# A change to a kernel

A Trainium2 kernel in raw Bass. Each change is traced through the code before it is run; then its result is given, and at the end why.

## The inputs

From the reference program:

~~~python
D_MODEL = 1024
BATCH = 1
SEQ = 256
DEPTH = 1
HEAD_DIM = 64
SWA_HEADS = 8
SWA_KV_HEADS = 2
SWA_WINDOW = 128
SWA_BLOCK = 128
MOBA_HEADS = 8
MOBA_BLOCK = 256
MOBA_TOPK = 3
MOBA_Q_CHUNK = 16
N_EXPERTS = 64
TOP_K = 8
N_GROUPS = 8
TOPK_GROUPS = 4
EXPERT_FF = 256
SHARED_FF = 256
ROUTED_SCALE = 2.5
DISPATCH_BLOCK = 128
DEEPNORM_ALPHA = (2.0 * DEPTH) ** 0.25
DEEPNORM_BETA = (8.0 * DEPTH) ** -0.25
LN_EPS = 1e-5
NEG_INF = -1e30
SWA_Q_W = SWA_HEADS * HEAD_DIM
SWA_KV_W = SWA_KV_HEADS * HEAD_DIM
MOBA_W = MOBA_HEADS * HEAD_DIM
IN_COLS = SWA_Q_W + 2 * SWA_KV_W + 3 * MOBA_W + 2 * D_MODEL
kernel_name = "hybrid_swa_moba_gated_moe_deepnorm"
F32 = jnp.float32
_drawn_inputs = setup_inputs
def setup_inputs(seed: int = 0) -> dict:
    key = jax.random.key(seed)
    ks = jax.random.split(key, 18)
    D, L, E, F = D_MODEL, DEPTH, N_EXPERTS, EXPERT_FF
    nrm = jax.random.normal
    col_scale = np.ones((IN_COLS,), np.float32)
    va0 = SWA_Q_W + SWA_KV_W
    col_scale[va0:va0 + SWA_KV_W] = DEEPNORM_BETA
    vb0 = SWA_Q_W + 2 * SWA_KV_W + 2 * MOBA_W
    col_scale[vb0:vb0 + MOBA_W] = DEEPNORM_BETA
    return {
        "x": nrm(ks[0], (BATCH, SEQ, D), F32),
        "w_in": nrm(ks[1], (L, D, IN_COLS), F32) * (D ** -0.5) * jnp.asarray(col_scale),
        "swa_sinks": nrm(ks[2], (L, SWA_HEADS), F32) * 0.5,
        "w_branch_swa": nrm(ks[3], (L, SWA_Q_W, D), F32) * (SWA_Q_W ** -0.5) * DEEPNORM_BETA,
        "w_branch_moba": nrm(ks[4], (L, MOBA_W, D), F32) * (MOBA_W ** -0.5) * DEEPNORM_BETA,
        "w_out": nrm(ks[5], (L, D, D), F32) * (D ** -0.5) * DEEPNORM_BETA,
        "ln1_g": 1.0 + 0.05 * nrm(ks[6], (L, D), F32),
        "ln1_b": 0.02 * nrm(ks[7], (L, D), F32),
        "w_router": nrm(ks[8], (L, D, E), F32) * (D ** -0.5),
        "router_bias": 0.01 * nrm(ks[9], (L, E), F32),
        "w_exp_gate": nrm(ks[10], (L, E, D, F), F32) * (D ** -0.5) * DEEPNORM_BETA,
        "w_exp_up": nrm(ks[11], (L, E, D, F), F32) * (D ** -0.5) * DEEPNORM_BETA,
        "w_exp_down": nrm(ks[12], (L, E, F, D), F32) * (F ** -0.5) * DEEPNORM_BETA,
        "w_sh_gate": nrm(ks[13], (L, D, SHARED_FF), F32) * (D ** -0.5) * DEEPNORM_BETA,
        "w_sh_up": nrm(ks[14], (L, D, SHARED_FF), F32) * (D ** -0.5) * DEEPNORM_BETA,
        "w_sh_down": nrm(ks[15], (L, SHARED_FF, D), F32) * (SHARED_FF ** -0.5) * DEEPNORM_BETA,
        "ln2_g": 1.0 + 0.05 * nrm(ks[16], (L, D), F32),
        "ln2_b": 0.02 * nrm(ks[17], (L, D), F32),
    }
def setup_inputs(seed=0):
    import zlib
    import numpy as np
    out = dict(_drawn_inputs(seed))
    spreads = {}
    factors = {'swa_sinks': 8.0, 'router_bias': 2.677, 'ln2_b': 2.881}
    for name, (base, spread) in spreads.items():
        noise = np.random.default_rng([zlib.crc32(name.encode()), seed]).standard_normal(out[name].shape)
        drawn = base * np.exp(spread * noise) if base else spread * noise
        out[name] = __import__('jax').numpy.asarray(drawn.astype(out[name].dtype))
    for name, factor in factors.items():
        out[name] = (out[name] * factor).astype(out[name].dtype)
    return out
~~~

## The kernel

This version passes the check below. Parts that the changes do not touch are left out, as marked.

~~~python
from contextlib import ExitStack
import concourse.bass as bass
from concourse import mybir
F32 = mybir.dt.float32
F32R = mybir.dt.float32r
BF16 = mybir.dt.bfloat16
I32 = mybir.dt.int32
ALU = mybir.AluOpType
ACT = mybir.ActivationFunctionType
AX_X = mybir.AxisListType.X
P = 128
SEQ = 256
TILES = SEQ // P
D = 1024
KC = D // P
HEAD_DIM = 64
SWA_HEADS = 8
MOBA_HEADS = 8
N_EXPERTS = 64
# ... lines 20 to 25 left out
LN_EPS = 1e-5
NEG_INF = -1e30
BIG = 3e38
# ... lines 29 to 34 stand in the diff
W_UP = KC * FF
W_DOWN = 2 * KC * FF
SLOTS = 64
PAIRS = N_EXPERTS // 2
ROUNDS = SEQ // SLOTS
# ... lines 40 to 45 stand in the diff
ATT_SCALE = HEAD_DIM ** -0.5
QKV_UNITS = 16
GATE_UNITS = 2 * D // P
# ... lines 49 to 58 left out
def block_program(nc, x, w_in, swa_sinks, w_branch_swa, w_branch_moba, w_out, ln1_g, ln1_b, w_router, router_bias,
                  w_exp_gate, w_exp_up, w_exp_down, w_sh_gate, w_sh_up, w_sh_down, ln2_g, ln2_b, out):
    with ExitStack() as ctx:
        def sem(name):
            return ctx.enter_context(nc.semaphore(name))
# ... lines 64 to 70 stand in the diff
        def at(name, offset, shape, dt=F32):
            n = mybir.dt.size(dt)
            for s in shape:
                n *= s
            assert sbuf_base + 4 * offset + n <= sbuf_end, name
            return nc.alloc_sbuf_tensor_at(name, [P, *shape], dt, offset=sbuf_base + 4 * offset)
        ring = at("ring", ring_at, [RING, SLOT])
        h_sb = at("h_sb", h_at, [TILES, D])
        ident = at("ident", const_at, [P])
        before = at("before", const_at + 128, [P], BF16)
# ... lines 81 to 86 stand in the diff
        q_moba = at("q_moba", work_at + 1024, [4, SEQ])
        k_swa = at("k_swa", work_at + 2048, [SEQ])[:, :]
        v_swa = at("v_swa", work_at + 2304, [TILES, P])[:, :, :]
        k_moba = at("k_moba", work_at + 2560, [4, SEQ])
        v_moba = at("v_moba", work_at + 3584, [TILES, 512])
        prob = at("prob", work_at + 4608, [2, 2, 384])
        hT = at("hT", work_at + 6144, [KC, SEQ])
        dist_swa = at("dist_swa", work_at + 8192, [384])
        dist_moba = at("dist_moba", work_at + 8576, [384])
        ln1_gb = at("ln1_gb", work_at + 2560, [2, D])
        sh_silu = at("sh_silu", work_at + 3072, [2, SEQ])
        sh_hidT = at("sh_hidT", work_at + 3584, [2, SEQ])
# ... lines 99 to 109 left out
        def piece(base, at, shape):
            n = 1
            for s in shape:
                n *= s
            v = base[:, at:at + n]
            if len(shape) == 2:
                v = v.rearrange("p (a b) -> p a b", b=shape[1])
            if len(shape) == 3:
                v = v.rearrange("p (a b c) -> p a b c", b=shape[1], c=shape[2])
            return v
# ... lines 120 to 140 left out
        masked = piece(tables, 768, (TILES, N_EXPERTS))
        expert_top = piece(tables, 896, (TILES, 8))
        expert_marked = piece(tables, 912, (TILES, N_EXPERTS))
        weight_sum = piece(tables, 1040, (TILES, 1))
        weight_inv = piece(tables, 1042, (TILES, 1))
# ... lines 146 to 167 stand in the diff
        ln1_in, ln2_in = sem("ln1_in"), sem("ln2_in")
# ... lines 169 to 175 stand in the diff
        scores_done, biased_done, max_done, exp_done = sem("scores_done"), sem("biased_done"), sem("max_done"), sem("exp_done")
# ... lines 177 to 183 stand in the diff
        shared_gu, shared_silu, shared_hid, shared_done = sem("shared_gu"), sem("shared_silu"), sem("shared_hid"), sem("shared_done")
        choose_ready, choose_w_ready = sem("choose_ready"), sem("choose_w_ready")
        gather_lo, gather_hi, xg_lo, xg_hi = sem("gather_lo"), sem("gather_hi"), sem("xg_lo"), sem("xg_hi")
        gate_up_done, silu_done, hid_ready = sem("gate_up_done"), sem("silu_done"), sem("hid_ready")
        turned, turned_ready = sem("turned"), sem("turned_ready")
        down_lo, down_hi, y_top_ready, y_ready = sem("down_lo"), sem("down_hi"), sem("y_top_ready"), sem("y_ready")
        choice_ready, part_ready, rem_ready = sem("choice_ready"), sem("part_ready"), sem("rem_ready")
        moe_done, round_ready = sem("moe_done"), sem("round_ready")
        R_LO, R_HI, R_GU, R_T = bank[0], bank[1], bank[2], bank[3]
        acc = [bank[4], bank[5], bank[6], bank[7]]
        w_out_bank = [bank[0], bank[1], bank[6], bank[7]]
        def static_zero(*counts):
            return all(isinstance(c, int) for c in counts) and sum(counts) == 0
# ... lines 197 to 202 left out
        def slot_down(s):
            return ring[:, s, W_DOWN:SLOT].rearrange("p (c n) -> p c n", c=FF // P)
        def chunk_view(c):
            w = min(CHUNK, IN_COLS - c * CHUNK)
            return ring[:, c, 0:KC * w].rearrange("p (k n) -> p k n", k=KC), w
        block = ctx.enter_context(nc.Block())
        PER_ROUND = [len(range(s, PAIRS, UNROLL)) for s in range(UNROLL)]
        def unit_outputs():
# ... lines 211 to 222 stand in the diff
                    res.append((k_moba[:, u - 10, :], b[:, 0:SEQ]))
                else:
                    res.append((v_moba[:, u - 14, :], b[:, :]))
# ... lines 226 to 244 stand in the diff
                sp.dma_start(b0[64 * i:64 * i + 64], w_branch_swa[0, 256 * i:256 * i + 256].rearrange("(c p) n -> p c n", p=64)).then_inc(branch_in[0], 16)
            sp.wait_ge(proj_done, 12)
            sp.dma_start(ring[:, 1, 0:4 * D].rearrange("p (c n) -> p c n", c=4),
                         w_branch_moba[0].rearrange("(c p) n -> p c n", p=P)).then_inc(branch_in[1], 16)
            w_out_v = w_out[0].rearrange("(k p) n -> p k n", p=P)
            sp.wait_ge(proj_done, QKV_UNITS)
            sp.dma_start(ring[:, 2, :].rearrange("p (k n) -> p k n", k=6), w_out_v[:, 0:6]).then_inc(w_out_in[0], 16)
            sp.wait_ge(proj_done, QKV_UNITS + 6)
            sp.dma_start(ring[:, 3, 0:2 * D].rearrange("p (k n) -> p k n", k=2), w_out_v[:, 6:8]).then_inc(w_out_in[1], 16)
            sp.wait_ge(proj_done, QKV_UNITS + 12)
            sp.dma_start(slot_gate(4), w_sh_gate[0].rearrange("(k p) f -> p k f", p=P)).then_inc(shared_in, 16)
            sp.dma_start(slot_up(4), w_sh_up[0].rearrange("(k p) f -> p k f", p=P)).then_inc(shared_in, 16)
            sp.dma_start(slot_down(4), w_sh_down[0].rearrange("(c p) n -> p c n", p=P)).then_inc(shared_in, 16)
            sp.wait_ge(att_ready, HEAD_PAIRS)
            sp.wait_ge(proj_done, UNITS)
            for i, v in enumerate((ln1_g, ln1_b)):
                sp.dma_start(ln1_gb[:, i, :], v[0:1, :].partition_broadcast(P)).then_inc(ln1_in, 16)
            load_expert(5, 5)
            sp.wait_ge(branch_done, KC)
            for e in (0, 1):
                load_expert(e, e)
# ... lines 266 to 273 stand in the diff
                    for j in range(UNROLL):
                        load_pair(it * UNROLL + j, j, rnd)
                for q in range(LOADS_PEELED + turns * UNROLL, PAIRS):
                    load_pair(q, q % UNROLL, rnd)
            load_rest(0)
            sp.wait_ge(over_ready, 1)
            more = sp.value_load(over[0:1, 0:1], min_val=0, max_val=1)
            with sp.If(more == 1):
                with sp.Fori(1, ROUNDS) as rnd:
                    sp.wait_ge(down_hi, rnd * PAIRS)
                    for q in range(LOADS_PEELED):
                        for i in range(2):
                            load_expert(2 * q + i, 2 * q + i)
                    load_rest(rnd)
                sp.wait_ge(down_hi, ROUNDS * PAIRS)
            sp.wait_ge(down_hi, PAIRS - 2)
# ... lines 290 to 296 stand in the diff
        def _(pool):
            n = 0
# ... lines 299 to 306 stand in the diff
            for dist in (dist_swa, dist_moba):
                step(pool.iota(dist[:, 0:256], [[1, 256]], base=-P, channel_multiplier=-1, allow_small_or_imprecise_dtypes=True))
                step(pool.iota(dist[:, 256:384], [[1, P]], base=0, channel_multiplier=-1, allow_small_or_imprecise_dtypes=True))
# ... lines 310 to 317 left out
                                    base=0, pattern=[[1, P]], channel_multiplier=-1))
            pool.iota(place_ids[:, :], [[1, SLOTS]], base=1, channel_multiplier=0,
                      allow_small_or_imprecise_dtypes=True).then_inc(const_ready, 1)
# ... lines 321 to 330 stand in the diff
                    pool.wait_ge(part_ready, 2)
                    pool.tensor_tensor(h_part[2][:, :, :], h_rem, h_part[1][:, :, :], ALU.subtract).then_inc(part_ready, 1)
        @block.scalar
# ... lines 334 to 339 stand in the diff
                act.activation(hT[:, 0:4, t * P:(t + 1) * P], bank[4 + 2 * t][:, :].rearrange("p (k n) -> p k n", k=4),
                               ACT.Copy).then_inc(xT_act, 1)
            units = unit_outputs()
            for u in range(0, QKV_UNITS, 2):
                act.wait_ge(proj_done, u + 1)
                act.activation(units[u][0], units[u][1], ACT.Copy).then_inc(proj_act, 1)
            act.wait_ge(sinks_in, 16)
            for pr in range(HEAD_PAIRS):
# ... lines 348 to 358 left out
                for g in (2 * pr, 2 * pr + 1):
                    act.wait_ge(proj_done, QKV_UNITS + g + 1)
                    act.activation(gates[:, g, :], bank[g % 2][:, 0:SEQ], ACT.Exp, scale=-1.0).then_inc(proj_act, 1)
                for h in range(2):
                    act.wait_ge(prob_turned, 2 * pr + h + 1)
# ... lines 364 to 383 stand in the diff
                           ACT.Exp, scale=-1.0).then_inc(logit_exp, 1)
            act.wait_ge(rem_ready, 1)
            act.activation(h_part[1][:, :, :], h_rem, ACT.Copy).then_inc(part_ready, 1)
            for c in range(2):
                act.wait_ge(shared_gu, c + 1)
                act.activation(sh_silu[:, c, :], bank[4 + 2 * c][:, 0:SEQ], ACT.Silu).then_inc(shared_silu, 1)
            def take_lo(n, rnd):
                act.wait_ge(gather_lo, rnd * PAIRS + n + 1)
                act.activation(xg[:, 0:4, :], R_LO[:, :].rearrange("p (k n) -> p k n", k=4), ACT.Copy).then_inc(xg_lo, 1)
            def take_turned(p, j, rnd, what):
# ... lines 394 to 396 left out
                if "choice" in what:
                    if not static_zero(p + 1, rnd):
                        act.wait_ge(choice_ready, rnd * PAIRS + p + 1)
                    last = act.activation(choice_wT[:, :], R_T[:, 256:512], ACT.Copy, accum_out=place_weight[(j + 1) % UNROLL])
                last.then_inc(turned_ready, 1)
            def pair(p, j, rnd, last):
                act.wait_ge(gate_up_done, rnd * PAIRS + p + 1)
# ... lines 404 to 409 stand in the diff
                for half, (b, done) in enumerate(((R_LO, down_lo), (R_HI, down_hi))):
                    act.wait_ge(done, rnd * PAIRS + p + 1)
                    act.activation(y_top[:, 512 * half:512 * half + 512], b[:, :], ACT.Copy).then_inc(y_top_ready, 1)
            def all_pairs(rnd):
# ... lines 414 to 416 left out
                with act.Fori(0, (PAIRS - 2) // UNROLL) as it:
                    for i in range(UNROLL):
                        pair(it * UNROLL + (1 + i), (1 + i) % UNROLL, rnd, False)
                pair(PAIRS - 1, (PAIRS - 1) % UNROLL, rnd, True)
            all_pairs(0)
            more = act.value_load(over[0:1, 0:1], min_val=0, max_val=1)
# ... lines 423 to 429 stand in the diff
            def step(ins):
                nonlocal n
                n += 1
                ins.then_inc(dve_step, 1)
                dve.wait_ge(dve_step, n)
            for t in range(TILES):
                dve.wait_ge(x_turned, 2 * t + 2)
                dve.tensor_copy(hT[:, 4:8, t * P:(t + 1) * P],
                                bank[5 + 2 * t][:, :].rearrange("p (k n) -> p k n", k=4)).then_inc(xT_dve, 1)
# ... lines 439 to 444 left out
            dve.wait_ge(const_ready, 2)
            def take_att(pr):
                att = q_swa[:, pr, :] if pr < SWA_PAIRS else q_moba[:, pr - SWA_PAIRS, :]
                dve.wait_ge(pv_done, pr + 1)
                dve.tensor_copy(att, bank[4][:, 0:SEQ]).then_inc(att_ready, 1)
            parts = (slice(0, 256), slice(256, 384))
            for pr in range(HEAD_PAIRS):
                dist = dist_swa if pr < SWA_PAIRS else dist_moba
                for h, (slope, head) in enumerate(heads_of(pr)):
# ... lines 454 to 458 left out
                    dve.scalar_tensor_tensor(out=p_ap, in0=dist[:, :], scalar=SLOPES[slope] / ATT_SCALE,
                                             in1=bank[2 + h][:, 0:384], op0=ALU.mult, op1=ALU.add).then_inc(biased_done, 1)
# ... lines 461 to 464 left out
                    if pr < SWA_PAIRS:
                        dve.tensor_scalar(neg_max[:, i, :], row_max[:, i, :], sinks8[:, head:head + 1], -ATT_SCALE,
                                          ALU.max, ALU.mult).then_inc(max_done, 1)
                    else:
                        dve.tensor_scalar(neg_max[:, i, :], row_max[:, i, :], -ATT_SCALE, None, ALU.mult).then_inc(max_done, 1)
                if pr >= 1:
                    take_att(pr - 1)
                for h in range(2):
                    i = 2 * pr + h
                    dve.wait_ge(exp_done, i + 1)
                    if pr < SWA_PAIRS:
                        step(dve.tensor_tensor(row_sum[:, i, :], row_sum[:, i, :], sink_exp[:, i, :], ALU.add))
                    step(dve.reciprocal(inv_sum[:, i, :], row_sum[:, i, :]))
                    for part, cols in enumerate(parts):
# ... lines 479 to 489 stand in the diff
                    g = gates[:, KC * b + j, :]
# ... lines 491 to 498 stand in the diff
                                                        in1=banks[2 * t + half][:, :], op0=ALU.mult, op1=ALU.add)
                    step(last)
                    for half in range(2):
# ... lines 502 to 526 stand in the diff
            dve.wait_ge(bias_in, 16)
            step(dve.tensor_tensor(biased, score, bias_r.unsqueeze(1).to_broadcast([P, TILES, N_EXPERTS]), ALU.add))
            groups = biased.rearrange("p t (g e) -> p (t g) e", e=PER_GROUP)
# ... lines 530 to 566 left out
            for c in range(2):
                dve.wait_ge(shared_silu, c + 1)
                dve.tensor_tensor(sh_hidT[:, c, :], sh_silu[:, c, :], bank[5 + 2 * c][:, 0:SEQ], ALU.mult).then_inc(shared_hid, 1)
# ... lines 570 to 576 left out
            dve.wait_ge(const_ready, 2)
# ... lines 578 to 582 left out
            def weigh(q, j, rnd):
                shape = [P, TILES, 2, SLOTS]
                dve.wait_ge(choose_ready, rnd * (PAIRS + 1) + q + 1)
                dve.tensor_tensor(choose_w[j][:, :, :].rearrange("p t (e s) -> p t e s", e=2),
                                  weight[:, :, bass.ds(2 * q, 2)].unsqueeze(3).to_broadcast(shape),
                                  choose[j][:, :, :].rearrange("p t (e s) -> p t e s", e=2), ALU.mult).then_inc(choose_w_ready, 1)
# ... lines 589 to 594 left out
            def pair(p, j, rnd, last):
# ... lines 596 to 600 left out
                dve.scalar_tensor_tensor(out=hid[:, :], in0=silu_sb[:, :], scalar=place_weight[j], in1=R_GU[:, FF:2 * FF],
                                         op0=ALU.mult, op1=ALU.mult).then_inc(hid_ready, 1)
# ... lines 603 to 606 left out
                for half, b in enumerate((R_LO, R_HI)):
                    cols = slice(512 * half, 512 * half + 512)
                    dve.wait_ge(y_top_ready, 2 * (rnd * PAIRS + p) + half + 1)
                    dve.tensor_tensor(y_rest[:, cols], b[:, :], y_top[:, cols].bitcast(F32), ALU.subtract).then_inc(y_ready, 1)
# ... lines 611 to 624 left out
            with dve.If(more == 1):
                with dve.Fori(1, ROUNDS) as rnd:
                    dve.wait_ge(turned, rnd * (PAIRS + 1))
# ... lines 628 to 635 stand in the diff
                for t in range(TILES):
                    for g in range(2):
                        for kk in range(4):
                            k = 4 * g + kk
                            last = pe.transpose(banks[2 * t + g][:, kk * P:(kk + 1) * P], h_sb[:, t, k * P:(k + 1) * P], ident[:, :])
                        last.then_inc(done, 1)
            pe.wait_ge(const_ready, 1)
            for t in range(TILES):
                pe.wait_ge(x_in[t], 16)
            turn([bank[4], bank[5], bank[6], bank[7]], x_turned)
            pe.wait_ge(xT_act, 2)
            pe.wait_ge(xT_dve, 2)
            def project(u):
                b = bank[u % 2]
# ... lines 650 to 656 stand in the diff
                            last = pe.matmul(b[:, t * P:(t + 1) * P], hT[:, k, t * P:(t + 1) * P], w[:, k, 640:768],
                                             start=(k == 0), stop=(k == KC - 1))
                elif u in (14, 15):
                    w, _ = chunk_view(2)
                    t = u - 14
                    for k in range(KC):
# ... lines 663 to 681 stand in the diff
                            last = pe.matmul(b[:, 0:SEQ], w[:, k, off:off + P], hT[:, k, :],
                                             start=(k == 0), stop=(k == KC - 1))
                last.then_inc(proj_done, 1)
            for u in range(QKV_UNITS):
                project(u)
            def score(pr):
                q = q_swa[:, pr, :] if pr < SWA_PAIRS else q_moba[:, pr - SWA_PAIRS, :]
                k = k_swa if pr < SWA_PAIRS else k_moba[:, pr - SWA_PAIRS, :]
                for h in range(2):
# ... lines 691 to 694 left out
                    pe.matmul(bank[2 + h][:, 256:384], q[rows, 0:P], k[rows, 0:P], start=True, stop=True).then_inc(scores_done, 1)
# ... lines 696 to 703 left out
            def times_v(pr):
                pe.wait_ge(probT_ready, 2 * pr + 2)
                if pr >= 1:
                    pe.wait_ge(att_ready, pr)
# ... lines 708 to 725 left out
            times_v(HEAD_PAIRS - 1)
            w_swa = ring[:, 0, 0:4 * D].rearrange("p (c n) -> p c n", c=4)
# ... lines 728 to 750 stand in the diff
                if j == 1:
# ... lines 752 to 771 stand in the diff
                                     start=(k == 0), stop=(k == KC - 1))
            last.then_inc(logits_done, 1)
            pe.wait_ge(shared_in, 48)
            for c in range(2):
# ... lines 776 to 779 left out
                last.then_inc(shared_gu, 1)
            pe.wait_ge(const_ready, 2)
            pe.wait_ge(chosen_ready, 1)
            cols = [slice(i * N_EXPERTS, (i + 1) * N_EXPERTS) for i in range(3)]
            pe.matmul(bank[3][:, cols[0]], before[:, :], chosen[:, 0, :], start=True, stop=True)
            pe.matmul(bank[3][:, cols[1]], ones[:, :], chosen[:, 0, :], start=True, stop=False)
# ... lines 786 to 799 stand in the diff
                    for kk in range(4):
                        k = 4 * g + kk
# ... lines 802 to 805 left out
                    last.then_inc(done, 1)
            def turn_choice(q, j, rnd):
                pe.wait_ge(choose_w_ready, rnd * (PAIRS + 1) + q + 1)
# ... lines 809 to 821 stand in the diff
                    pe.wait_ge(gate_up_in[2 * j + i], fill * 32)
                for k in range(KC):
                    for i in range(2):
# ... lines 825 to 830 stand in the diff
                    gather(p + 1, (j + 1) % UNROLL, rnd)
                    turn_choice(p + 1, (j + 1) % UNROLL, rnd)
                pe.wait_ge(hid_ready, rnd * PAIRS + p + 1)
                for c in range(FF // P):
                    last = pe.transpose(R_T[:, c * P:(c + 1) * P], hid[:, c * P:(c + 1) * P], ident[:, :])
# ... lines 836 to 845 left out
                for i in range(2):
                    pe.wait_ge(down_in[2 * j + i], fill * 16)
                for half, (b, done) in enumerate(((R_LO, down_lo), (R_HI, down_hi))):
# ... lines 849 to 853 left out
                    last.then_inc(done, 1)
# ... lines 855 to 871 left out
            with pe.If(more == 1):
                with pe.Fori(1, ROUNDS) as rnd:
                    pe.wait_ge(y_ready, 2 * rnd * PAIRS)
                    scatter((PAIRS - 1) % UNROLL)
# ... lines 876 to 882 stand in the diff
    import numpy as np
    import concourse.bacc as bacc
# ... lines 885 to 887 left out
    for name in _INS:
        a = np.ascontiguousarray(inputs[name])
        arrays[f"in_{name}_dram"] = a
        args.append(nc.dram_tensor(f"in_{name}_dram", a.shape, mybir.dt.from_np(a.dtype), kind="ExternalInput").ap())
# ... lines 892 to 895 left out
~~~

## The check

Each version is built for the chip and then run in the instruction-level simulator with its race detector on. The run must end, and the outputs must be finite and agree with the reference within bounds. A version can fail by a data race, a semaphore race, a deadlock, NaN or inf, wrong values, a read of memory that it has not written, or a refusal by the build. The simulator fills memory that was never written with NaN and refuses most reads of bytes that still belong to an earlier tile.

## Change 1, to the kernel above

~~~diff
--- before.py
+++ after.py
@@ -29,6 +29,7 @@
 IN_COLS = 4352
 CHUNK = 768
 N_CHUNKS = -(-IN_COLS // CHUNK)
+K_COL = 512
 GATE_COL = 2304
 RING = 6
 SLOT = 3 * KC * FF
@@ -40,6 +41,7 @@
 UNROLL = RING // 2
 LOADS_PEELED = UNROLL
 EXTRA = 2
+LN_DVE_COLS, LN_POOL_COLS = slice(0, 768), slice(768, D)
 SWA_PAIRS = SWA_HEADS // 2
 HEAD_PAIRS = (SWA_HEADS + MOBA_HEADS) // 2
 SLOPES = [2.0 ** (-8.0 * (i + 1) / (SWA_HEADS + MOBA_HEADS)) for i in range(SWA_HEADS + MOBA_HEADS)]
@@ -64,7 +66,7 @@
         bank = [ctx.enter_context(nc.psum_tensor(f"bank{i}", [P, 512], F32)) for i in range(8)]
         ring_at, h_at = 0, RING * SLOT
         const_at = h_at + TILES * D
-        gates_at = const_at + 832
+        gates_at = const_at + 896
         work_at = gates_at + GATE_UNITS * SEQ
         sbuf_base = -(-nc.sbuf_base // 32) * 32
         sbuf_end = nc.sbuf_usable_end
@@ -81,6 +83,7 @@
         ones = at("ones", const_at + 192, [P], BF16)
         place_ids = at("place_ids", const_at + 256, [SLOTS])
         wr_sb = at("wr_sb", const_at + 320, [KC, N_EXPERTS])
+        bias_r = at("bias_r", const_at + 832, [N_EXPERTS])[:, :]
         gates = at("gates", gates_at, [GATE_UNITS, SEQ])
         tables = at("tables", gates_at, [GATE_UNITS * SEQ])
         q_swa = at("q_swa", work_at, [4, SEQ])
@@ -146,22 +149,23 @@
         most = piece(tables, 1044, (1,))
         over_f = piece(tables, 1045, (1,))
         over = piece(tables, 1046, (1,)).bitcast(I32)
-        ln_stats = piece(tables, 1048, (TILES, 12))
-        ln_mv = piece(tables, 1072, (TILES, 2))
-        ln_rstd = piece(tables, 1076, (TILES, 1))
-        ln_shift = piece(tables, 1078, (TILES, 1))
-        ln_var = piece(tables, 1080, (TILES, 1))
-        ln_root = piece(tables, 1082, (TILES, 1))
         masked_sum = piece(tables, 1088, (TILES, N_EXPERTS))
-        bias_r = piece(tables, 1216, (N_EXPERTS,))
         chosen = piece(tables, 1280, (TILES * N_EXPERTS // 2,)).bitcast(BF16).rearrange("p (t e) -> p t e", t=TILES)
         weight = piece(tables, 1408, (TILES, W66))
         place = piece(tables, 1544, (TILES, W66))
         place_weight = [piece(tables, 1680 + 2 * i, (1,)) for i in range(3)]
         h_rem = piece(tables, 1792, (TILES, D))
+        ln_stats = piece(tables, 3840, (TILES, 12))
+        ln_mv = piece(tables, 3864, (TILES, 2))
+        ln_rstd = piece(tables, 3868, (TILES, 1))
+        ln_var = piece(tables, 3870, (TILES, 1))
+        ln_root = piece(tables, 3872, (TILES, 1))
+        ln_shift = piece(tables, 3874, (TILES, 1))
+        unused = piece(tables, 3876, (1,))
         ln2_gb = piece(ring[:, RING - 2, :], 0, (2, D))
         x_in = [sem(f"x_in{t}") for t in range(TILES)]
         w_in_in = [sem(f"w_in_in{c}") for c in range(N_CHUNKS)]
+        kv_swa_in = sem("kv_swa_in")
         branch_in = [sem("branch_swa_in"), sem("branch_moba_in")]
         w_out_in = [sem("w_out_in0"), sem("w_out_in1")]
         shared_in, sinks_in, router_in, bias_in = sem("shared_in"), sem("sinks_in"), sem("router_in"), sem("bias_in")
@@ -169,7 +173,7 @@
         gate_up_in = [sem(f"gate_up_in{s}") for s in range(RING)]
         down_in = [sem(f"down_in{s}") for s in range(RING)]
         out_done = sem("out_done")
-        const_step, const_ready = sem("const_step"), sem("const_ready")
+        pool_step, const_ready = sem("pool_step"), sem("const_ready")
         dve_step, act_step = sem("dve_step"), sem("act_step")
         x_turned, xT_act, xT_dve = sem("x_turned"), sem("xT_act"), sem("xT_dve")
         proj_done, proj_act, proj_dve = sem("proj_done"), sem("proj_act"), sem("proj_dve")
@@ -177,7 +181,8 @@
         prob_ready, prob_turned, probT_ready = sem("prob_ready"), sem("prob_turned"), sem("probT_ready")
         pv_done, att_ready = sem("pv_done"), sem("att_ready")
         branch_done, mix_ready, w_out_done = sem("branch_done"), sem("mix_ready"), sem("w_out_done")
-        ln_var_ready, ln_root_ready, ln_stat, ln_norm, ln_gain, ln_ready = sem("ln_var_ready"), sem("ln_root_ready"), sem("ln_stat"), sem("ln_norm"), sem("ln_gain"), sem("ln_ready")
+        ln_var_ready, ln_root_ready, ln_rstd_ready, ln_norm = sem("ln_var_ready"), sem("ln_root_ready"), sem("ln_rstd_ready"), sem("ln_norm")
+        ln_dve, ln_pool = sem("ln_dve"), sem("ln_pool")
         h_turned, hT_act, hT_dve = sem("h_turned"), sem("hT_act"), sem("hT_dve")
         logits_done, logit_exp = sem("logits_done"), sem("logit_exp")
         chosen_ready, lines_done, over_ready = sem("chosen_ready"), sem("lines_done"), sem("over_ready")
@@ -211,12 +216,12 @@
             res = []
             for u in range(QKV_UNITS):
                 b = bank[u % 2]
-                if u < 4:
-                    res.append((q_swa[:, u, :], b[:, 0:SEQ]))
-                elif u == 4:
+                if u == 0:
                     res.append((k_swa, b[:, 0:SEQ]))
-                elif u == 5:
+                elif u == 1:
                     res.append((v_swa, b[:, 0:SEQ].rearrange("p (t n) -> p t n", t=TILES)))
+                elif u < 6:
+                    res.append((q_swa[:, u - 2, :], b[:, 0:SEQ]))
                 elif u < 10:
                     res.append((q_moba[:, u - 6, :], b[:, 0:SEQ]))
                 elif u < 14:
@@ -226,19 +231,30 @@
             return res
         @block.sync
         def _(sp):
-            def load_expert(e, slot):
+            def load_gate_up(e, slot):
                 sp.dma_start(slot_gate(slot), w_exp_gate[0, e].rearrange("(k p) f -> p k f", p=P)).then_inc(gate_up_in[slot], 16)
                 sp.dma_start(slot_up(slot), w_exp_up[0, e].rearrange("(k p) f -> p k f", p=P)).then_inc(gate_up_in[slot], 16)
+            def load_down(e, slot):
                 sp.dma_start(slot_down(slot), w_exp_down[0, e].rearrange("(c p) n -> p c n", p=P)).then_inc(down_in[slot], 16)
+            def load_expert(e, slot):
+                load_gate_up(e, slot)
+                load_down(e, slot)
             def load_pair(q, j, rnd):
+                sp.wait_ge(gate_up_done, rnd * PAIRS + q - (UNROLL - 1))
+                for i in range(2):
+                    load_gate_up(2 * q + i, 2 * j + i)
                 sp.wait_ge(down_hi, rnd * PAIRS + q - (UNROLL - 1))
                 for i in range(2):
-                    load_expert(2 * q + i, 2 * j + i)
+                    load_down(2 * q + i, 2 * j + i)
             sp.dma_start(h_sb[:, 0, :], x[0, 0:P, :]).then_inc(x_in[0], 16)
             w_in_v = w_in[0].rearrange("(k p) n -> p k n", p=P)
             for c in range(N_CHUNKS):
                 v, w = chunk_view(c)
-                sp.dma_start(v, w_in_v[:, :, c * CHUNK:c * CHUNK + w]).then_inc(w_in_in[c], 16)
+                if c == 0:
+                    for cols, loaded in ((slice(K_COL, w), kv_swa_in), (slice(0, K_COL), w_in_in[0])):
+                        sp.dma_start(v[:, :, cols], w_in_v[:, :, cols]).then_inc(loaded, 16)
+                else:
+                    sp.dma_start(v, w_in_v[:, :, c * CHUNK:c * CHUNK + w]).then_inc(w_in_in[c], 16)
             sp.wait_ge(proj_done, 6)
             b0 = ring[:, 0, 0:4 * D].rearrange("p (c n) -> p c n", c=4)
             for i in range(2):
@@ -266,8 +282,8 @@
             sp.wait_ge(w_out_done, 2)
             for e in (2, 3):
                 load_expert(e, e)
-            sp.wait_ge(shared_done, 1)
-            load_expert(4, 4)
+            sp.wait_ge(shared_gu, 2)
+            load_gate_up(4, 4)
             def load_rest(rnd):
                 turns = (PAIRS - LOADS_PEELED) // UNROLL
                 with sp.Fori(1, 1 + turns) as it:
@@ -290,7 +306,8 @@
             for i, v in enumerate((ln2_g, ln2_b)):
                 sp.dma_start(ln2_gb[:, i, :], v[0:1, :].partition_broadcast(P)).then_inc(ln2_in, 16)
             for t in range(TILES):
-                sp.wait_ge(ln_ready, TILES + t + 1)
+                sp.wait_ge(ln_dve, TILES + t + 1)
+                sp.wait_ge(ln_pool, TILES + t + 1)
                 sp.dma_start(out[0, t * P:(t + 1) * P, :], h_sb[:, t, :]).then_inc(out_done, 16)
             sp.wait_ge(out_done, 16 * TILES)
         @block.gpsimd
@@ -299,8 +316,8 @@
             def step(ins):
                 nonlocal n
                 n += 1
-                ins.then_inc(const_step, 1)
-                pool.wait_ge(const_step, n)
+                ins.then_inc(pool_step, 1)
+                pool.wait_ge(pool_step, n)
             step(pool.memset(ident[:, :], 0.0))
             pool.affine_select(out=ident[:, :], in_=ident[:, :], compare_op=ALU.not_equal, fill=1.0,
                                base=0, pattern=[[-1, P]], channel_multiplier=1).then_inc(const_ready, 1)
@@ -321,10 +338,11 @@
             for l, (gb, loaded) in enumerate(((ln1_gb, ln1_in), (ln2_gb, ln2_in))):
                 pool.wait_ge(loaded, 32)
                 for t in range(TILES):
-                    pool.wait_ge(ln_gain, l * TILES + t + 1)
-                    pool.tensor_tensor(h_sb[:, t, :], h_sb[:, t, :], gb[:, 1, :], ALU.add).then_inc(ln_ready, 1)
+                    v = h_sb[:, t, LN_POOL_COLS]
+                    pool.wait_ge(ln_norm, l * TILES + t + 1)
+                    step(pool.tensor_tensor(v, v, gb[:, 0, LN_POOL_COLS], ALU.mult))
+                    pool.tensor_tensor(v, v, gb[:, 1, LN_POOL_COLS], ALU.add).then_inc(ln_pool, 1)
                 if l == 0:
-                    pool.wait_ge(ln_ready, TILES)
                     pool.wait_ge(part_ready, 1)
                     pool.tensor_tensor(h_rem, h_sb[:, :, :], h_part[0][:, :, :], ALU.subtract).then_inc(rem_ready, 1)
                     pool.wait_ge(rem_ready, 1)
@@ -334,6 +352,7 @@
         def _(act):
             act.dma_start(h_sb[:, 1, :], x[0, P:2 * P, :]).then_inc(x_in[1], 16)
             act.dma_start(sinks, swa_sinks[0:1, :].partition_broadcast(P)).then_inc(sinks_in, 16)
+            act.dma_start(bias_r, router_bias[0:1, :].partition_broadcast(P)).then_inc(bias_in, 16)
             act.dma_start(wr_sb[:, :, :], w_router[0].rearrange("(k p) e -> p k e", p=P)).then_inc(router_in, 16)
             for t in range(TILES):
                 act.wait_ge(x_turned, 2 * t + 1)
@@ -364,20 +383,32 @@
                     if pr >= 2:
                         act.wait_ge(pv_done, pr - 1)
                     act.activation(probT[:, pr % 2, h, :], bank[5 + h][:, 0:384], ACT.Copy).then_inc(probT_ready, 1)
-            def normalise(l):
-                act.wait_ge(ln_var_ready, l + 1)
-                act.activation(ln_root, ln_var, ACT.Sqrt).then_inc(ln_root_ready, 1)
-                act.wait_ge(ln_stat, l + 1)
-                for t in range(TILES):
-                    act.activation(h_sb[:, t, :], h_sb[:, t, :], ACT.Identity, bias=ln_shift[:, t, :],
-                                   scale=ln_rstd[:, t, :]).then_inc(ln_norm, 1)
-            normalise(0)
-            act.dma_start(bias_r, router_bias[0:1, :].partition_broadcast(P)).then_inc(bias_in, 16)
-            for t in range(TILES):
-                act.wait_ge(h_turned, 2 * t + 1)
-                act.activation(hT[:, 0:4, t * P:(t + 1) * P], bank[2 + 2 * t][:, :].rearrange("p (k n) -> p k n", k=4),
-                               ACT.Copy).then_inc(hT_act, 1)
-            act.wait_ge(ln_ready, TILES)
+            def load_table(function):
+                act.activation(unused, ident[:, 0:1], function)
+            def root(l, t):
+                act.wait_ge(ln_var_ready, l * TILES + t + 1)
+                act.activation(ln_root[:, t, :], ln_var[:, t, :], ACT.Sqrt).then_inc(ln_root_ready, 1)
+            def take_turned_h(t, g):
+                act.wait_ge(h_turned, 2 * t + g + 1)
+                act.activation(hT[:, 4 * g:4 * g + 4, t * P:(t + 1) * P],
+                               bank[2 + 2 * t + g][:, :].rearrange("p (k n) -> p k n", k=4), ACT.Copy).then_inc(hT_act, 1)
+            def centre(l, t):
+                act.wait_ge(ln_rstd_ready, l * TILES + t + 1)
+                v = h_sb[:, t, LN_POOL_COLS]
+                act.activation(v, v, ACT.Identity, bias=ln_shift[:, t, :], scale=ln_rstd[:, t, :]).then_inc(ln_norm, 1)
+            act.wait_ge(mix_ready, KC)
+            act.wait_ge(const_ready, 1)
+            load_table(ACT.Sqrt)
+            root(0, 0)
+            centre(0, 0)
+            take_turned_h(0, 0)
+            take_turned_h(0, 1)
+            root(0, 1)
+            centre(0, 1)
+            load_table(ACT.Exp)
+            take_turned_h(1, 0)
+            act.wait_ge(ln_dve, TILES)
+            act.wait_ge(ln_pool, TILES)
             act.activation(h_part[0][:, :, :], h_sb[:, :, :], ACT.Copy).then_inc(part_ready, 1)
             act.wait_ge(logits_done, 1)
             act.activation(r_exp, bank[0][:, 0:2 * P].rearrange("p (t e) -> p t e", t=TILES)[:, :, 0:N_EXPERTS],
@@ -404,6 +435,9 @@
                 if not static_zero(p, rnd):
                     act.wait_ge(hid_ready, rnd * PAIRS + p)
                 act.activation(silu_sb[:, :], R_GU[:, 0:FF], ACT.Silu).then_inc(silu_done, 1)
+                if static_zero(p, rnd):
+                    act.wait_ge(shared_done, 1)
+                    act.dma_start(slot_down(4), w_exp_down[0, 4].rearrange("(c p) n -> p c n", p=P)).then_inc(down_in[4], 16)
                 if not last:
                     take_lo(p + 1, rnd)
                 take_turned(p, j, rnd, "hidden" if last else "hidden and choice")
@@ -423,7 +457,10 @@
             with act.If(more == 1):
                 with act.Fori(1, ROUNDS) as rnd:
                     all_pairs(rnd)
-            normalise(1)
+            load_table(ACT.Sqrt)
+            for t in range(TILES):
+                root(1, t)
+                centre(1, t)
         @block.vector
         def _(dve):
             n = 0
@@ -479,11 +516,12 @@
                         p_ap = prob[:, pr % 2, h, cols]
                         last = dve.tensor_scalar(p_ap, p_ap, inv_sum[:, i, part:part + 1], None, ALU.mult)
                     last.then_inc(prob_ready, 1)
+                if pr == HEAD_PAIRS - 1:
+                    take_att(pr)
                 dve.wait_ge(proj_act, QKV_UNITS // 2 + 2 * pr + 2)
                 g = gates[:, 2 * pr:2 * pr + 2, :]
                 step(dve.tensor_scalar(g, g, 1.0, None, ALU.add))
                 step(dve.reciprocal(g, g))
-            take_att(HEAD_PAIRS - 1)
             for j in range(KC):
                 dve.wait_ge(branch_done, j + 1)
                 for b in range(2):
@@ -491,8 +529,9 @@
                     last = dve.tensor_tensor(g, g, bank[2 + 2 * (j % 2) + b][:, 0:SEQ], ALU.mult)
                 step(last)
                 dve.tensor_tensor(gates[:, j, :], gates[:, j, :], gates[:, KC + j, :], ALU.add).then_inc(mix_ready, 1)
-            def layer_norm(l, gb, loaded, banks):
+            def layer_norm(l, gb, loaded, banks, banks_done):
                 for t in range(TILES):
+                    dve.wait_ge(banks_done, t + 1)
                     for half in range(2):
                         cols = slice(512 * half, 512 * half + 512)
                         last = dve.scalar_tensor_tensor(out=h_sb[:, t, cols], in0=h_sb[:, t, cols], scalar=ALPHA,
@@ -502,25 +541,25 @@
                         last = dve.bn_stats(ln_stats[:, t, 6 * half:6 * half + 6], h_sb[:, t, 512 * half:512 * half + 512])
                     step(last)
                     step(dve.bn_aggr(ln_mv[:, t, :], ln_stats[:, t, :]))
-                dve.tensor_scalar(ln_var, ln_mv[:, :, 1:2], LN_EPS, None, ALU.add).then_inc(ln_var_ready, 1)
-                dve.wait_ge(ln_root_ready, l + 1)
-                step(dve.reciprocal(ln_rstd, ln_root))
-                dve.scalar_tensor_tensor(out=ln_shift, in0=ln_mv[:, :, 0:1], scalar=-1.0, in1=ln_rstd,
-                                         op0=ALU.mult, op1=ALU.mult).then_inc(ln_stat, 1)
-                dve.wait_ge(loaded, 32)
-                for t in range(TILES):
-                    dve.wait_ge(ln_norm, l * TILES + t + 1)
-                    dve.tensor_tensor(h_sb[:, t, :], h_sb[:, t, :], gb[:, 0, :], ALU.mult).then_inc(ln_gain, 1)
-            dve.wait_ge(w_out_done, 2)
-            layer_norm(0, ln1_gb, ln1_in, w_out_bank)
+                    dve.tensor_scalar(ln_var[:, t, :], ln_mv[:, t, 1:2], LN_EPS, None, ALU.add).then_inc(ln_var_ready, 1)
+                    if t == 0:
+                        dve.wait_ge(loaded, 32)
+                    v = h_sb[:, t, LN_DVE_COLS]
+                    step(dve.scalar_tensor_tensor(out=v, in0=v, scalar=ln_mv[:, t, 0:1], in1=gb[:, 0, LN_DVE_COLS],
+                                                  op0=ALU.subtract, op1=ALU.mult))
+                    dve.wait_ge(ln_root_ready, l * TILES + t + 1)
+                    step(dve.reciprocal(ln_rstd[:, t, :], ln_root[:, t, :]))
+                    dve.scalar_tensor_tensor(out=ln_shift[:, t, :], in0=ln_mv[:, t, 0:1], scalar=-1.0, in1=ln_rstd[:, t, :],
+                                             op0=ALU.mult, op1=ALU.mult).then_inc(ln_rstd_ready, 1)
+                    dve.scalar_tensor_tensor(out=v, in0=v, scalar=ln_rstd[:, t, :], in1=gb[:, 1, LN_DVE_COLS],
+                                             op0=ALU.mult, op1=ALU.add).then_inc(ln_dve, 1)
+            layer_norm(0, ln1_gb, ln1_in, w_out_bank, w_out_done)
             dve.memset(group_sum, -BIG)
             dve.memset(group_pick, -BIG)
             dve.memset(weight, 0.0)
             step(dve.memset(place, 0.0))
-            for t in range(TILES):
-                dve.wait_ge(h_turned, 2 * t + 2)
-                dve.tensor_copy(hT[:, 4:8, t * P:(t + 1) * P],
-                                bank[3 + 2 * t][:, :].rearrange("p (k n) -> p k n", k=4)).then_inc(hT_dve, 1)
+            dve.wait_ge(h_turned, 2 * TILES)
+            dve.tensor_copy(hT[:, 4:8, P:SEQ], bank[5][:, :].rearrange("p (k n) -> p k n", k=4)).then_inc(hT_dve, 1)
             dve.wait_ge(logit_exp, 1)
             step(dve.tensor_scalar(r_one, r_exp, 1.0, None, ALU.add))
             step(dve.reciprocal(score, r_one))
@@ -628,8 +667,7 @@
                     dve.tensor_scalar(place_ids[:, :], place_ids[:, :], float(SLOTS), None, ALU.add).then_inc(round_ready, 1)
                     dve.wait_ge(round_ready, rnd)
                     all_pairs(rnd)
-            dve.wait_ge(moe_done, 1)
-            layer_norm(1, ln2_gb, ln2_in, acc)
+            layer_norm(1, ln2_gb, ln2_in, acc, moe_done)
         @block.tensor
         def _(pe):
             def turn(banks, done):
@@ -650,7 +688,7 @@
                 if u >= 2:
                     who, count = evacuated(u - 2)
                     pe.wait_ge(proj_act if who == "act" else proj_dve, count)
-                if u == 5:
+                if u == 1:
                     w, _ = chunk_view(0)
                     for t in range(TILES):
                         for k in range(KC):
@@ -663,19 +701,19 @@
                         last = pe.matmul(b[:, :], hT[:, k, t * P:(t + 1) * P], w[:, k, 256:768],
                                          start=(k == 0), stop=(k == KC - 1))
                 else:
-                    if u < 5:
-                        col = P * u
+                    if u < 6:
+                        col = K_COL if u == 0 else 0
                     elif u < 14:
                         col = 768 + 128 * (u - 6)
                     else:
                         col = GATE_COL + P * (u - QKV_UNITS)
                     c, off = col // CHUNK, col % CHUNK
-                    pe.wait_ge(w_in_in[c], 16)
+                    pe.wait_ge(kv_swa_in if u == 0 else w_in_in[c], 16)
                     w, _ = chunk_view(c)
                     for k in range(KC):
-                        if u < SWA_PAIRS:
+                        if 2 <= u < 6:
                             for g in range(2):
-                                col = HEAD_DIM * (SWA_PAIRS * g + u)
+                                col = HEAD_DIM * (SWA_PAIRS * g + u - 2)
                                 last = pe.matmul(b[64 * g:64 * g + 64, 0:SEQ], w[:, k, col:col + HEAD_DIM], hT[:, k, :],
                                                  start=(k == 0), stop=(k == KC - 1))
                         else:
@@ -728,23 +766,24 @@
             w_moba = ring[:, 1, 0:4 * D].rearrange("p (c n) -> p c n", c=4)
             w_o = [ring[:, 2, :].rearrange("p (k n) -> p k n", k=6)[:, k, :] for k in range(6)]
             w_o += [ring[:, 3, 0:2 * D].rearrange("p (k n) -> p k n", k=2)[:, k, :] for k in range(2)]
-            def project_out(k):
+            def project_out(k, t):
                 pe.wait_ge(mix_ready, k + 1)
-                for t in range(TILES):
-                    for half in range(2):
-                        last = pe.matmul(w_out_bank[2 * t + half][:, :], gates[:, k, t * P:(t + 1) * P],
-                                         w_o[k][:, 512 * half:512 * half + 512], start=(k == 0), stop=(k == KC - 1))
-                    if k == KC - 1:
-                        last.then_inc(w_out_done, 1)
+                for half in range(2):
+                    last = pe.matmul(w_out_bank[2 * t + half][:, :], gates[:, k, t * P:(t + 1) * P],
+                                     w_o[k][:, 512 * half:512 * half + 512], start=(k == 0), stop=(k == KC - 1))
+                if k == KC - 1:
+                    last.then_inc(w_out_done, 1)
             pe.wait_ge(branch_in[0], 32)
             pe.wait_ge(branch_in[1], 16)
-            pe.wait_ge(att_ready, HEAD_PAIRS)
+            pe.wait_ge(att_ready, HEAD_PAIRS - 1)
             pe.wait_ge(biased_done, 2 * HEAD_PAIRS)
             for j in range(KC):
                 if j >= 2:
                     pe.wait_ge(mix_ready, j - 1)
                 for b, (w, att) in enumerate(((w_swa, q_swa), (w_moba, q_moba))):
                     for c in range(4):
+                        if j == 0 and b == 1 and c == 3:
+                            pe.wait_ge(att_ready, HEAD_PAIRS)
                         last = pe.matmul(bank[2 + 2 * (j % 2) + b][:, 0:SEQ], w[:, c, j * P:(j + 1) * P], att[:, c, :],
                                          start=(c == 0), stop=(c == 3))
                 last.then_inc(branch_done, 1)
@@ -752,20 +791,24 @@
                     pe.wait_ge(w_out_in[0], 16)
                     pe.wait_ge(w_out_in[1], 16)
                     pe.wait_ge(proj_act, QKV_UNITS // 2 + GATE_UNITS)
-                if j >= 1:
-                    project_out(j - 1)
-            project_out(KC - 1)
-            for t in range(TILES):
-                pe.wait_ge(ln_ready, t + 1)
+                if 1 <= j < KC - 1:
+                    for t in range(TILES):
+                        project_out(j - 1, t)
+            for t in range(TILES):
+                project_out(KC - 2, t)
+                project_out(KC - 1, t)
+            for t in range(TILES):
                 for g in range(2):
+                    pe.wait_ge((ln_dve, ln_pool)[g], t + 1)
                     for kk in range(4):
                         k = 4 * g + kk
                         last = pe.transpose(bank[2 + 2 * t + g][:, kk * P:(kk + 1) * P], h_sb[:, t, k * P:(k + 1) * P], ident[:, :])
                     last.then_inc(h_turned, 1)
-            pe.wait_ge(hT_act, 2)
-            pe.wait_ge(hT_dve, 2)
-            pe.wait_ge(router_in, 16)
-            for t in range(TILES):
+                pe.wait_ge(hT_act, 2 + t)
+                if t == 0:
+                    pe.wait_ge(router_in, 16)
+                else:
+                    pe.wait_ge(hT_dve, 1)
                 for k in range(KC):
                     last = pe.matmul(bank[0][:, t * P:(t + 1) * P], hT[:, k, t * P:(t + 1) * P],
                                      wr_sb[:, k, :].unsqueeze(1).to_broadcast([P, 2, N_EXPERTS]),
@@ -786,14 +829,15 @@
             pe.matmul(bank[3][:, cols[1]], before[:, :], chosen[:, 1, :], start=False, stop=True)
             pe.matmul(bank[3][:, cols[2]], ones[:, :], chosen[:, 0, :], start=True, stop=False)
             pe.matmul(bank[3][:, cols[2]], ones[:, :], chosen[:, 1, :], start=False, stop=True).then_inc(lines_done, 1)
-            pe.wait_ge(shared_hid, 2)
-            for t in range(TILES):
-                for half in range(2):
-                    for c in range(2):
-                        last = pe.matmul(acc[2 * t + half][:, :], sh_hidT[:, c, t * P:(t + 1) * P],
-                                         slot_down(4)[:, c, 512 * half:512 * half + 512],
-                                         start=(c == 0), stop=(c == 1))
-            last.then_inc(shared_done, 1)
+            def shared_down():
+                pe.wait_ge(shared_hid, 2)
+                for t in range(TILES):
+                    for half in range(2):
+                        for c in range(2):
+                            last = pe.matmul(acc[2 * t + half][:, :], sh_hidT[:, c, t * P:(t + 1) * P],
+                                             slot_down(4)[:, c, 512 * half:512 * half + 512],
+                                             start=(c == 0), stop=(c == 1))
+                last.then_inc(shared_done, 1)
             def gather(q, j, rnd):
                 pe.wait_ge(choose_ready, rnd * (PAIRS + 1) + q + 1)
                 for g, (b, done) in enumerate(((R_LO, gather_lo), (R_HI, gather_hi))):
@@ -809,13 +853,14 @@
                 for t in range(TILES):
                     last = pe.transpose(R_T[:, 256 + t * P:256 + (t + 1) * P], choose_w[j][:, t, :], ident[:, :])
                 return last
-            def scatter(j):
+            def scatter(j, done=None):
                 for t in range(TILES):
                     for half in range(2):
                         for y in (y_top, y_rest):
                             last = pe.matmul(acc[2 * t + half][:, :], choiceT[j][:, t * P:(t + 1) * P],
                                              y[:, 512 * half:512 * half + 512], start=False, stop=False, skip_group_check=True)
-                return last
+                    if done is not None:
+                        last.then_inc(done, 1)
             def pair(p, turn_no, j, rnd, first, last_pair):
                 fill = rnd * PER_ROUND[j] + turn_no + 1
                 for i in range(2):
@@ -825,6 +870,8 @@
                         last = pe.matmul(R_GU[64 * i:64 * i + 64, :], xg[:, k, 64 * i:64 * i + 64],
                                          slot_gate_up(2 * j + i)[:, k, :, :], start=(k == 0), stop=(k == KC - 1))
                 last.then_inc(gate_up_done, 1)
+                if static_zero(p, rnd):
+                    shared_down()
                 if not last_pair:
                     if not first:
                         pe.wait_ge(y_ready, 2 * (rnd * PAIRS + p))
@@ -876,7 +923,7 @@
                     all_pairs(rnd)
                 pe.wait_ge(y_ready, 2 * ROUNDS * PAIRS)
             pe.wait_ge(y_ready, 2 * PAIRS)
-            scatter((PAIRS - 1) % UNROLL).then_inc(moe_done, 1)
+            scatter((PAIRS - 1) % UNROLL, moe_done)
 _INS = ["x", "w_in", "swa_sinks", "w_branch_swa", "w_branch_moba", "w_out", "ln1_g", "ln1_b", "w_router", "router_bias",
         "w_exp_gate", "w_exp_up", "w_exp_down", "w_sh_gate", "w_sh_up", "w_sh_down", "ln2_g", "ln2_b"]
 def kernel(**inputs):
~~~

### Trace

1. Hunks, in order.
   - Constants `K_COL` and `LN_*_COLS`; `gates_at` moves up 64 words; `bias_r` goes to `const_at + 832`.
   - `ln_*` scratch moves from `tables` 1048 to 3840 and up; `unused` is added; semaphores `kv_swa_in`, `ln_rstd_ready`, `ln_dve`, `ln_pool` are added, `const_step` becomes `pool_step`, and `ln_stat`, `ln_gain`, `ln_ready` go.
   - Units 0 to 5 are reordered to k, v, q0..q3; chunk 0 loads in two DMAs.
   - Expert loads split into gate/up and down; expert 4's down load moves to the scalar queue.
   - Layer norm is split by columns and by tile over DVE, ACT and Pool.
   - `take_att(7)` moves earlier; the PE's `att_ready` wait is split.
   - `project_out` goes per tile; router transposes and logits go per tile.
   - `shared_down` moves into pair 0; `scatter` signals per tile.

2. Space. `wr_sb` spans const 320..832, `bias_r` 832..896, and `gates_at` is const + 896. No overlap. Growth is 256 bytes per partition.

3. Projection. Unit 0 has `col = 512`, so c = 0, off = 512, columns 512:640, behind `kv_swa_in`. Unit 1 reads 640:768 with no wait of its own. Who loaded it? The same DMA, `slice(K_COL, w)`, already awaited by unit 0 on the same queue. Unit 2 waits `w_in_in[0]` and reads columns 64·(4g+0); unit 5 reads 64·(4g+3), at most 512. `unit_outputs` gives `q_swa[:, u - 2]`, a match. SP overwrites slot 0 after `proj_done` 6, when units 0..5 have finished.

4. Attention tail. Can `take_att(7)` inside the loop hang? It needs `pv_done` 8, hence `probT_ready` 16. ACT at pr = 7 needs gate projections and `prob_turned`; the latter follows `prob_ready`, incremented just above. Neither needs DVE's gate reciprocals. The PE begins the branch at `att_ready` 7; only `att[:, 3]` with b = 1 is pair 7, and that waits for 8. Bank 4, read by `take_att(7)`, is first rewritten at j = 1, after that wait. Closed.

5. `project_out`. j = 1 does k = 0, j = 6 does k = 5, j = 7 does none; the final loop does k = 6, 7 for t = 0 and then t = 1. Each bank gets k 0..7 in order with one start. `w_out_done` becomes 1 while the PE still reads `gates[:, 6:8]` for t = 1. Does DVE overwrite those? `ln_stats` at 3840 is row 15 of `gates`; the PE reads rows 0..7 only. Row 15's last reader is the mix at j = 7, before `mix_ready` 8, which precedes `w_out_done`. The ACT write of `unused` waits `mix_ready` KC. The lower-table memsets follow both tiles, hence `w_out_done` 2. `h_rem` ends at 3840 exactly, so the new scratch survives it. The DVE reads banks 0, 1 while the PE writes 6, 7, so no bank is shared.

6. Norm arithmetic. DVE columns 0:768: (v − mean)·g, stepped, then ·rstd + b. ACT columns 768:1024: v·rstd + shift with shift = −mean·rstd, then Pool ·g, stepped, + b. Both equal the reference form. `bn_aggr` and the reciprocal are stepped before their scalar reads. `ln_rstd_ready` follows `bn_stats`, so the ACT write to `h_sb` is ordered after DVE's full-row reads. Pool operands are all SBUF.

7. Norm schedule. ACT runs root(0,0), centre(0,0), two `take_turned_h`, root(0,1). `h_turned` 1 and 2 need `ln_dve` 1 and `ln_pool` 1, both from tile 0. DVE stalls in tile 1 until root(0,1), after `h_turned` 2; no cycle. The PE's g = 1 transposes cover columns 512:1024, partly DVE columns; its queue already waited `ln_dve` t+1 for g = 0. For t = 1, ACT takes bank 4 at `h_turned` 3 and DVE takes bank 5 at 4; the PE waits `hT_act` 3 and `hT_dve` 1. Counts agree.

8. Logits into bank 0 at t = 0: was tile 0's w_out sum read? `ln_dve` 1 came after that read. At t = 1 start clears bank 0's bits, but by the Trainium skill's PSUM page only bits are cleared, not data, and the first group is complete.

9. Removed `ln_ready` wait in Pool. Pool now reads all of `h_sb` after `part_ready` 1; ACT gave that only after `ln_dve` and `ln_pool` reached 2. The h_rem subtraction is covered.

10. Expert loads. `load_pair(3)` waits `gate_up_done` 1 before gate/up and `down_hi` 1 before down: slot j's former pair q−3 is finished in each part. Gate/up of slot 4 waits `shared_gu` 2. The slot 4 down DMA waits `shared_done`, emitted in pair 0 after `gate_up_done`; ACT waits after `silu_done`, and the PE's `shared_down` needs only `shared_hid` 2, already produced. The next `down_in[4]` increment, for pair 5, waits `down_hi` 3, which needs this DMA consumed, so a count of 16 has one source. Later rounds pass a register `rnd`, so `static_zero` is false and the extra load does not repeat.

11. `shared_down` after pair 0's gate/up: acc banks 4..7 held shared gate/up results, read before `shared_hid` 2. The first scatter comes after a later pair's start, so start=True precedes every accumulation. Could something overwrite `sh_hidT` (work + 3584) meanwhile? Its pair-stage neighbours, lines 99 to 109, are left out; the printed lines show no overlap with a live writer.

12. Final norm. `scatter(..., moe_done)` increments once per tile on the PE, in order; DVE waits t+1 and reads acc[2t], acc[2t+1]. The other printed `scatter` call ignores the return. SP's stores wait `ln_dve` and `ln_pool` 3, then 4. `ln_rstd` reuse in l = 1 is ordered through `ln_norm` and Pool. `ln2_gb` is loaded after `down_hi` 30, when pair 29 on slots 4 and 5 is finished; the round-0 down load to slot 4 was consumed by then.

13. Weighing. No fault follows from the printed lines. The riskiest new access is the DVE statistics write while the PE still reads `gates` for tile 1; `ln_stats = piece(tables, 3840, ...)` places it outside rows 0..7 and closes it. The residual doubt is the longer life of `sh_hidT` beside unprinted buffers. The forecast is a pass.

Verdict before the run: it passes the check (chance of passing: 77 in 100).

### Result

The version passed the check.

## Why change 1 passed

A near version failed with a semaphore race:

~~~text
SemaphoreRace: PE (I-1788) waits for semaphore $102 w_in_in0 >= 16, which can be met by SP (I-95) (incremented it to 16) and also by SP (I-96) (incremented it to 32): on hardware the wait may pass after either.
~~~

From that version to this one:

~~~diff
--- before.py
+++ after.py
@@ -166,4 +166,5 @@
         x_in = [sem(f"x_in{t}") for t in range(TILES)]
         w_in_in = [sem(f"w_in_in{c}") for c in range(N_CHUNKS)]
+        kv_swa_in = sem("kv_swa_in")
         branch_in = [sem("branch_swa_in"), sem("branch_moba_in")]
         w_out_in = [sem("w_out_in0"), sem("w_out_in1")]
@@ -251,6 +252,6 @@
                 v, w = chunk_view(c)
                 if c == 0:
-                    for cols in (slice(K_COL, w), slice(0, K_COL)):
-                        sp.dma_start(v[:, :, cols], w_in_v[:, :, cols]).then_inc(w_in_in[c], 16)
+                    for cols, loaded in ((slice(K_COL, w), kv_swa_in), (slice(0, K_COL), w_in_in[0])):
+                        sp.dma_start(v[:, :, cols], w_in_v[:, :, cols]).then_inc(loaded, 16)
                 else:
                     sp.dma_start(v, w_in_v[:, :, c * CHUNK:c * CHUNK + w]).then_inc(w_in_in[c], 16)
@@ -708,5 +709,5 @@
                         col = GATE_COL + P * (u - QKV_UNITS)
                     c, off = col // CHUNK, col % CHUNK
-                    pe.wait_ge(w_in_in[c], 32 if 2 <= u < 6 else 16)
+                    pe.wait_ge(kv_swa_in if u == 0 else w_in_in[c], 16)
                     w, _ = chunk_view(c)
                     for k in range(KC):
~~~

The easiest place to break is the split of chunk 0. It is now loaded by two DMAs from one queue, and the PE wants the K/V columns before the rest arrive. This version gives each DMA its own semaphore: `((slice(K_COL, w), kv_swa_in), (slice(0, K_COL), w_in_in[0]))`, and unit 0 waits `kv_swa_in if u == 0 else w_in_in[c]`. A count of 16 then has one source. Unit 1 reads columns 640:768 of the same first DMA, so unit 0's earlier wait on the PE queue covers it, and units 2 to 5 wait `w_in_in[0]`.

The near version put both DMAs on `w_in_in[c]` and waited `32 if 2 <= u < 6 else 16`. The message says the wait for 16 can be met by I-95 or I-96; the waiting I-1788 is likely unit 0's. The kernel before the change was safe because a single DMA raised `w_in_in[0]`.

The rule is in the message. The Trainium skill's page on DMA bandwidth and descriptors agrees: DMAs in flight together on one semaphore can fill its count before the first has landed, and completion is not FIFO per issuing engine. On a chip the near version could read stale weights; not run.

The trace in hindsight. The forecast was right. Step 3 decided it: it found that unit 0 waits `kv_swa_in`, that unit 1 reads columns loaded by that same DMA, and that unit 2 waits `w_in_in[0]`. It did not ask what one shared semaphore would have done. Step 13 named the statistics write beside `gates` as the riskiest access, while the near run shows the risk in the split load.

Steps 10 and 11 lean partly on left-out lines, the `all_pairs` bodies and the buffer layout beside `sh_hidT`. The pass settles, for the simulator's check, the open doubt about `sh_hidT`; it settles nothing about the chip.

To carry over. When one DMA is split in two so that a consumer can start on the first part, check that the early wait's semaphore is raised by that part alone, or that the other part's increment is ordered after that wait or after the increments it counts, and that each unit's columns lie in the part it waited for.
